# A change to a kernel

A Trainium2 kernel in raw Bass for eight cores. Each change is traced through the code before it is run; then its result is given, and at the end why.

## The inputs

From the reference program:

~~~python
D_MODEL = 1024
BATCH = 16
SEQ = 256
DEPTH = 1
DEC_BATCH = 2
DEC_SEQ = 1024
PAST_LEN = 512
GRID_W = 64
GLA_HEADS = 4
GLA_DK = 64
GLA_DV = 128
GLA_QK = GLA_HEADS * GLA_DK
GLA_WIDTH = GLA_HEADS * GLA_DV
GLA_GATE_RANK = 16
GLA_GATE_TEMP = 16.0
GLA_CHUNK = 64
DIFF_HEADS = 4
DIFF_DH = 64
DIFF_DV = 2 * DIFF_DH
DIFF_QK = DIFF_HEADS * 2 * DIFF_DH
DIFF_WIDTH = DIFF_HEADS * DIFF_DV
MIX_WIDTH = GLA_WIDTH + DIFF_WIDTH
ROPE_PAIRS = DIFF_DH // 4
ROPE_BASE = 10000.0
Q_BLOCK = 128
EPS = 1e-6
PROJ_SIZES = (GLA_QK, GLA_QK, GLA_WIDTH, GLA_GATE_RANK, GLA_GATE_RANK, DIFF_QK, DIFF_QK, DIFF_WIDTH, MIX_WIDTH)
PROJ_WIDTH = 3616
def setup_inputs(seed: int = 0) -> dict:
    key = jax.random.key(seed)
    ks = jax.random.split(key, 19)
    def nrm(k, shape, s):
        return s * jax.random.normal(k, shape, jnp.float32)
    return {
        'x_prompt': nrm(ks[0], (BATCH, SEQ, D_MODEL), 1.0),
        'x_sample': nrm(ks[1], (DEC_BATCH, DEC_SEQ, D_MODEL), 1.0),
        'cache_diff_k': nrm(ks[2], (DEC_BATCH, DEPTH, PAST_LEN, DIFF_HEADS, 2, DIFF_DH), 1.0),
        'cache_diff_v': nrm(ks[3], (DEC_BATCH, DEPTH, PAST_LEN, DIFF_HEADS, DIFF_DV), 1.0),
        'state_gla_fwd': nrm(ks[4], (DEC_BATCH, DEPTH, GLA_HEADS, GLA_DK, GLA_DV), 1.0),
        'state_gla_bwd': nrm(ks[5], (DEC_BATCH, DEPTH, GLA_HEADS, GLA_DK, GLA_DV), 1.0),
        'c': nrm(ks[6], (DEC_BATCH, D_MODEL), 1.0),
        'c_ctx': nrm(ks[7], (D_MODEL,), 1.0),
        'norm_gain': 1.0 + nrm(ks[8], (DEPTH, D_MODEL), 0.02),
        'w_mod': nrm(ks[9], (DEPTH, D_MODEL, 3 * D_MODEL), D_MODEL ** -0.5),
        'b_mod': nrm(ks[10], (DEPTH, 3 * D_MODEL), 0.02),
        'w_in': nrm(ks[11], (DEPTH, D_MODEL, PROJ_WIDTH), D_MODEL ** -0.5),
        'w_gla_alpha': nrm(ks[12], (DEPTH, 2, GLA_GATE_RANK, GLA_QK), GLA_GATE_RANK ** -0.5),
        'b_gla_alpha': 1.0 + nrm(ks[13], (DEPTH, 2, GLA_QK), 0.5),
        'diff_lambda': nrm(ks[14], (DEPTH, 4, DIFF_DH), 0.1),
        'gla_head_gain': 1.0 + nrm(ks[15], (DEPTH, GLA_DV), 0.02),
        'diff_head_gain': 1.0 + nrm(ks[16], (DEPTH, DIFF_DV), 0.02),
        'w_out': nrm(ks[17], (DEPTH, MIX_WIDTH, D_MODEL), MIX_WIDTH ** -0.5),
        'final_gain': 1.0 + nrm(ks[18], (D_MODEL,), 0.02),
    }
~~~

## The kernel

This version passes the check below. Parts that the changes do not touch are left out, as marked.

~~~python
import math
from contextlib import ExitStack
import numpy as np
import concourse.bass as bass
import concourse.mybir as mybir
from concourse.bass_utils import run_bass_kernel_spmd
F32 = mybir.dt.float32
BF16 = mybir.dt.bfloat16
AF = mybir.ActivationFunctionType
ALU = mybir.AluOpType
AX = mybir.AxisListType
N_CORES = 8
D = 1024
EPS = 1e-6
NTOK = 1536
NTILE = 12
PROJ = 3616
LAM_INIT = 0.2
SCALE_GLA = 0.125
SCALE_ATT = 0.125
C_LF01, C_LB01, C_LF16, C_LB16, C_MSF16, C_MSB16, C_ID, C_R, C_ONES, C_ONES16 = [i * 128 for i in range(10)]
C_TM = 10 * 128
NCONST = 10 * 128 + 4
M_DIR, M_DIR16, M_LR, M_SAME = 0, 6, 12, 16
NMASK = 16 + 3 * 128
SAME = {(0, 1): 0, (0, 2): 1, (1, 2): 2}
ARENA_BYTES = 207 * 1024
class Region:
    def __init__(self, arena, base, end):
        self.arena, self.base, self.cur, self.end = arena, base, base, end
# ... lines 31 to 43 left out
class Eng:
    def __init__(self, e, own):
        self.e, self.own, self.n, self.passed = e, own, 0, {}
    def wait_ge(self, sem, value):
        if value > self.passed.get(sem.name, 0):
            self.e.wait_ge(sem, value)
            self.passed[sem.name] = value
    def step(self, ins):
        ins.then_inc(self.own, 1)
        self.n += 1
        return self.n
def spread(main, side, lead=0):
    o, done = [], 0
    for n, it in enumerate(main):
        o += it
        if n >= lead:
            want = len(side) * (n - lead + 1) // (len(main) - lead)
            for s in side[done:want]:
                o += s
            done = want
    return o
def attention_steps():
    jobs = [(ci, h, p) for ci in range(3) for h in range(4) for p in range(1 if ci < 2 else 6)]
    steps = [[("qk",) + jobs[0], ("qk",) + jobs[1]]]
    for n, job in enumerate(jobs):
        st = [("qk",) + jobs[n + 2]] if n + 2 < len(jobs) else []
        st.append(("av",) + job)
        if job[2] == (0 if job[0] < 2 else 5):
            st.append(("ap",) + job[:2])
        steps.append(st)
    return steps
def work_order():
    o = []
    o += [("sq", 0), ("st", 0), ("rs", 0), ("xn", 0)] + [("md", nb) for nb in range(3)]
    o += [("sq", 1), ("st", 1), ("rs", 1), ("xn", 1), ("md", 3), ("mt",), ("h", 0), ("h", 1)]
    main = [("gq", 0, 0), ("gq", 1, 0)] + [("ab", T) for T in range(4)] + [("gq", 0, 1), ("gq", 1, 1)]
    main += [("ab", T) for T in range(4, 8)] + [("gv", T) for T in range(8)]
    main += [("ab", T) for T in range(8, 12)] + [("gv", T) for T in range(8, 12)]
    late = {("gv", 1): [("sq", 2)], ("gv", 3): [("st", 2), ("rs", 2), ("xn", 2)], ("gv", 5): [("h", 2)]}
    for T in range(12):
        after = main[main.index(("ab", T)) + 2]
        if T < 6:
            late.setdefault(after, []).insert(0, ("tr", T))
        if T % 2:
            late.setdefault(after, []).insert(0, ("lr", T // 2))
    for it in main:
        o += [it] + late.get(it, [])
    main, pend = [], []
    for h in range(4):
        main.append([("dq", h), ("rx", "q", h, 1)] + pend)
        pend = [("rr", "q", h, 1)]
    for h in range(4):
        main.append([("dk", h), ] + pend + [("rx", "k", h, 0), ("rx", "k", h, 1)])
        pend = []
        main.append([("dp", h), ("rr", "k", h, 0), ("rr", "k", h, 1)])
    side = [[("gz", u)] for u in (6, 7, 8, 0, 1)] + [[("gw", 8)], [("gz", 2)], [("gw", 7)], [("gz", 3)], [("gw", 6)], [("od",)],
            [("gz", 4)], [("gw", 0)], [("gz", 5)], [("gw", 1)], [("gw", 2)], [("gw", 3)], [("gw", 4)], [("gw", 5)]]
    o += spread(main, side)
    main = [[("G", 0, T)] for T in range(6)] + [[("dv", T)] for T in (8, 0, 9, 1, 10, 2, 11, 3, 4, 5, 6, 7)]
    main += [[("G", 1, T)] for T in range(6)]
    def post(T, half):
        return [[("hs", T, half)], [("hs", T + 1, half)], [("hp", T, half)], [("hp", T + 1, half)], [("ot", T, half)], [("ot", T + 1, half)]]
    steps = attention_steps()
    side = [[it] for it in (("gc", 0), ("gd", 0), ("gc", 1), ("oA",), ("ga", 0), ("gA", 0), ("gc", 2), ("ga", 1), ("gc", 3), ("gd", 1), ("go", 0),
                            ("ga", 2), ("gA", 1), ("hs", 0, 0), ("gc", 4), ("hs", 1, 0), ("ga", 3), ("hp", 0, 0), ("gc", 5), ("gd", 2), ("hp", 1, 0),
                            ("go", 1), ("gA", 2), ("ot", 0, 0), ("ga", 4), ("hs", 2, 0))]
    side += [steps[0], [("ot", 1, 0)], [("hs", 3, 0)], [("ga", 5)], [("hp", 2, 0)], steps[1], [("hp", 3, 0)], [("go", 2)], steps[2],
             [("ot", 2, 0)], [("hs", 4, 0)], steps[3], [("ot", 3, 0)], [("hs", 5, 0)], steps[4], [("hp", 4, 0)], steps[5], [("hp", 5, 0)], steps[6],
             [("ot", 4, 0)], steps[7], [("ot", 5, 0)], steps[8]]
    o += spread(main, side, 1)
    o += [("mr", 4), ("mr", 5)] + [("gb", i, nb) for i in range(2) for nb in range(2)]
    ends = post(0, 1) + [[("op", 0)], [("op", 1)], [("fs", 0)], [("fs", 1)], [("fn", 0)], [("fn", 1)]]
    ends += post(2, 1) + [[("op", 2)], [("op", 3)], [("fs", 2)], [("fs", 3)], [("fn", 2)], [("fn", 3)]]
    rest = steps[9:]
    for h in range(3):
        n = 6 * h + 6
        rest[n] = rest[n] + [("hs", "s", h)]
        rest[n + 1] = rest[n + 1] + [("hp", "s", h)]
        rest[n + 3] = rest[n + 3] + [("ot", "s", h)]
    o += spread(rest, ends)
    o += [("op", 4), ("op", 5), ("hs", "s", 3), ("hp", "s", 3), ("ot", "s", 3)]
    o += [("oq", 4), ("oq", 5), ("fs", 4), ("fs", 5), ("fn", 4), ("fn", 5)]
    return o
def evacuator(it):
    k = it[0]
    if k in ("rs", "gz", "gw", "gc", "gd", "od", "gb", "ot", "qk", "dv"):
        return "A"
    if k in ("ab", "gv", "gq", "tr", "dp"):
        return "A" if it[1] % 2 else "D"
    return "D"
NBANKS = {"st": 1, "mr": 1, "md": 1, "gq": 1, "ab": 1, "tr": 1, "lr": 1, "gv": 1, "dq": 2, "rr": 1, "gb": 1, "dk": 2, "dp": 1,
          "dv": 1, "G": 1, "gz": 1, "gw": 1, "gc": 1, "gd": 1, "od": 1, "gA": 2, "oA": 2, "ga": 2, "go": 2, "ot": 1, "qk": 2, "av": 2, "op": 2}
def build_program():
    nc = bass.Bass("TRN2", target_bir_lowering=False)
    def din(name, shape):
        return nc.dram_tensor(name, list(shape), F32, kind="ExternalInput").ap()
    def dout(name, shape):
        return nc.dram_tensor(name, list(shape), F32, kind="ExternalOutput").ap()
    xT_d = din("xT", [8, 128, NTOK])
    xtm_d = din("xtm", [768, D])
    cvT_d = din("cvT", [128, 8, 2])
    gainT_d = din("gainT", [128, 8])
# ... lines 146 to 169 left out
    with es:
        sems = {}
        def sem(name):
            if name not in sems:
                sems[name] = es.enter_context(nc.semaphore(name))
            return sems[name]
        P, A, V, G_, S_ = [Eng(e, sem("own_" + n)) for n, e in
                           (("pe", nc.tensor), ("act", nc.scalar), ("dve", nc.vector), ("pool", nc.gpsimd), ("sp", nc.sync))]
        ORDER = work_order()
        WHERE = {it: n for n, it in enumerate(ORDER)}
        NTH = {}
        BANKS, BEFORE, EV = {}, {}, {}
        count = {}
        held = {}
        def last_read(it):
            k = it[0]
            if k == "st":
                return WHERE[("rs", it[1])]
            if k in ("dq", "dk"):
                return WHERE[("rx", k[1], it[1], 1)]
            if k == "go":
                return WHERE[("hp", 2 * it[1] + 1, 0)]
            if k == "av":
                return WHERE[("ap",) + it[1:3]]
            if k == "md":
                return WHERE[("mt",)]
            if k == "op" and it[1] >= 4:
                return WHERE[("oq", it[1])]
            return WHERE[it]
        def free_banks(it):
            sets = [(b,) for b in range(8)] if NBANKS[it[0]] == 1 else [(b, b + 1) for b in (0, 2, 4, 6)]
            age = {c: max(last_read(held[b]) if b in held else -1 for b in c) for c in sets}
            c = min(sets, key=lambda c_: age[c_])
            if age[c] >= WHERE[it]:
                raise RuntimeError("no bank for %s" % (it,))
            return list(c)
        for it in ORDER:
            k = it[0]
            count[k] = count.get(k, 0) + 1
# ... lines 209 to 212 left out
            if k in NBANKS:
                if k == "av" and it[3] > 0:
                    BANKS[it], BEFORE[it] = BANKS[it[:3] + (0,)], []
                elif k == "md" and it[1] > 0:
                    BANKS[it], BEFORE[it] = BANKS[("md", 0)], []
                else:
# ... lines 219 to 222 left out
        for it in ORDER:
            k = it[0]
            if k == "st":
                EV[it] = EV[("rs", it[1])]
            if k == "av":
                EV[it] = EV[("ap",) + it[1:3]]
            if k in ("dq", "dk"):
                EV[it] = EV[("rx", k[1], it[1], 1)]
            if k == "go":
                EV[it] = EV[("hp", 2 * it[1] + 1, 0)]
            if k == "md":
                EV[it] = EV[("mt",)]
            if k == "op" and it[1] >= 4:
                EV[it] = EV[("oq", it[1])]
        MM = {it: (sem("mm_" + it[0]), NTH[it]) for it in ORDER if it[0] in NBANKS}
        psum = nc.alloc_psum_tensor("psb", [128, 8, 512], F32)
        banks = [psum[:, i, :] for i in range(8)]
        def psb(it, i=0):
            return banks[BANKS[it][i]]
        def psb2(it):
            return psum[:, BANKS[it][0]:BANKS[it][0] + 2, :]
        arena = nc.alloc_sbuf_tensor("arena", [128, ARENA_BYTES], mybir.dt.uint8)
# ... lines 245 to 271 left out
        def zone(n):
            r = Region(arena, z0.cur, z0.cur + n)
            z0.cur += n
            if z0.cur > ARENA_BYTES:
                raise RuntimeError("arena too small by %d" % (z0.cur - ARENA_BYTES))
            return r
        def again(z, skip=0):
            return Region(arena, z.base + skip, z.end)
# ... lines 280 to 295 left out
        woutb = t.take([128, 8, D], BF16)
# ... lines 297 to 312 left out
        E = [t.take([128, 2, 512], BF16) for _ in range(4)]
        t = again(z5, 9 * 1024)
        od2 = t.take([128, 2, 4, 128], F32)
        xt = [t.take([128, D], F32) for _ in range(2)]
# ... lines 317 to 330 left out
        oT1 = t.take([128, 6, 4, 128], BF16)
# ... lines 332 to 343 left out
        EB = [t.take([128, 2, 256], F32) for _ in range(2)]
# ... lines 345 to 368 left out
        H_ACT = [(0, 3, 6), (0, 1, 2, 3, 4, 5), (0, 1, 2, 3, 4, 5)]
        H_DONE = [(3, 5), (9, 7), (15, 9)]
        def h_chunk(e, blk, kc):
            if kc in H_ACT[blk]:
                e.wait_ge(sem("hA"), (H_DONE[blk - 1][0] if blk else 0) + H_ACT[blk].index(kc) + 1)
            else:
                e.wait_ge(sem("hD"), (H_DONE[blk - 1][1] if blk else 0) + [c_ for c_ in range(8) if c_ not in H_ACT[blk]].index(kc) + 1)
        def h_done(e, blk):
            e.wait_ge(sem("hA"), H_DONE[blk][0])
            e.wait_ge(sem("hD"), H_DONE[blk][1])
        OWN = [(0, 512), (512, 256)]
        SAMPLE = [(512, 512), (1024, 512)]
        PROMPTS = [(0, 512)]
        xT_v = xT_d.rearrange("k p t -> p k t")
        WJOBS = [("win", 512), ("win", 1056), ("win", 1568), ("win", 2592), ("win", 2080), ("win", 3104), ("mod", 4), ("mod", 5)]
        WAT = {j: i for i, j in enumerate(WJOBS)}
        def wslot(job):
            i = WAT[job]
            return wbuf[i % 3], sem("d_w%d" % (i % 3)), 16 * (i // 3 + 1)
        def last(kind, *start):
            return [it for it in ORDER if it[:1 + len(start)] == (kind,) + start][-1]
        WLAST = [last("gv"), last("dq"), last("dp"), last("G", 0), last("dv"), last("G", 1), last("mr"), last("mr")]
        WLAST[2] = max(last("dp"), last("dk"), key=lambda it: WHERE[it])
        JOBS = [it for it in ORDER if it[0] == "qk"]
        RX = [it for it in ORDER if it[0] == "rx"]
        POSTS = [it[1:] for it in ORDER if it[0] == "hs"]
        OPS = [it for it in ORDER if it[0] == "op" and it[1] < 4 or it[0] == "oq"]
        ONO = {it[1]: i + 1 for i, it in enumerate(OPS)}
        PNO = {p: i for i, p in enumerate(POSTS)}
        STORES = [it for it in ORDER if it[0] in ("dp", "dv") and it[1] < 4]
        SNO = {it: i for i, it in enumerate(STORES)}
        FIRST, FIRST_MID, SECOND, SECOND_MID = range(4)
        def gla_buffers_free(e):
            e.wait_ge(sem("ropeadd"), 12)
            e.wait_ge(*MM[last("rr")])
        def first_weights_done(e):
            e.wait_ge(*MM[last("ab")])
            e.wait_ge(*MM[last("tr")])
            e.wait_ge(*MM[last("lr")])
        def sums_done(e):
            for k_ in ("gw", "gc", "gd", "od", "oA", "gA"):
                e.wait_ge(*MM[last(k_)])
        def kblock(ci, h, kb):
            if ci < 2:
                T = 2 * ci + kb
            elif kb < 4:
                return ckT[h][:, kb * 128:(kb + 1) * 128], cv1[kb][:, h, 0:129]
            else:
                T = kb
            return dkT[:, h, T * 128:(T + 1) * 128], dv1[T][:, h, 0:129]
        def pe():
            def mm(out, lhsT, rhs, start, stop):
                return nc.tensor.matmul(out, lhsT=lhsT, rhs=rhs, start=start, stop=stop)
            def fm(it, wb, c0, ranges):
                for kc in range(8):
                    for ri, (t0, nt) in enumerate(ranges):
                        h_chunk(P, (t0 + nt - 1) // 512, kc)
                        ins = mm(psb(it, ri)[:, 0:nt], wb[:, kc, c0:c0 + 128], hT[t0 // 512][:, kc, t0 % 512:t0 % 512 + nt],
                                 kc == 0, kc == 7)
                ins.then_inc(MM[it][0], 1)
            def tm(it, wb, c0, n, T):
                for kc in range(8):
                    h_chunk(P, T // 4, kc)
                    ins = mm(psb(it)[:, 0:n], hT[T // 4][:, kc, (T % 4) * 128:(T % 4 + 1) * 128], wb[:, kc, c0:c0 + n],
                             kc == 0, kc == 7)
                ins.then_inc(MM[it][0], 1)
            ident = constb[:, C_ID:C_ID + 128]
            for it in ORDER:
                k = it[0]
                if k in NBANKS:
                    for b in BEFORE[it]:
                        P.wait_ge(*EV[b])
                if k == "st":
                    b = it[1]
                    P.wait_ge(sem("onesb"), 1)
# ... lines 444 to 492 left out
                elif k == "rr":
# ... lines 494 to 497 left out
                    P.wait_ge(sem("rxA"), n)
                    mm(psb(it)[:, 0:nt], constb[:, C_R:C_R + 128], rx[(n - 1) % 4][:, 0:nt], True, True).then_inc(MM[it][0], 1)
                elif k == "gb":
                    _, i, nb = it
                    P.wait_ge(sem("selr"), 1)
                    P.wait_ge(*EV[("mr", 5)])
                    mm(psb(it), selr[:, i, :], mrow_g[0:2, nb * 512:(nb + 1) * 512], True, True).then_inc(MM[it][0], 1)
                elif k == "gz":
                    u = it[1]
# ... lines 507 to 537 left out
                elif k == "gc":
                    T = it[1]
# ... lines 540 to 568 left out
                elif k == "gA":
# ... lines 570 to 573 left out
                    for second in range(2 if p_ < 2 else 1):
                        for d in range(2):
                            T = 2 * p_ + (d ^ second)
# ... lines 577 to 593 left out
                elif k == "ga":
                    T = it[1]
# ... lines 596 to 603 left out
                elif k == "go":
                    p_ = it[1]
                    P.wait_ge(sem("sxb"), p_ + 1)
                    for i in range(2):
                        T = 2 * p_ + i
                        P.wait_ge(*EV[("ga", T)])
                        for j in range(2):
                            for hp in range(2):
                                h = 2 * j + hp
                                ob = psb(it, hp)[:, (i * 2 + j) * 128:(i * 2 + j + 1) * 128]
                                for d in range(2):
                                    mm(ob, attm[T % 3][:, hp * 2 + j, d * 128:(d + 1) * 128], gv_tm[T][:, h * 128:(h + 1) * 128], d == 0, False)
                                ds = [d for d in range(2) if p_ == 2 or d != i]
                                for d in ds:
                                    sb_ = sxb[p_] if d != i else s_inb
                                    ins = mm(ob, qtil[T][hp * 64:(hp + 1) * 64, d, j, :], sb_[hp * 64:(hp + 1) * 64, d * 2 + j, :], False, d == ds[-1])
                    ins.then_inc(MM[it][0], 1)
                elif k == "ot":
                    n = PNO[it[1:]]
                    P.wait_ge(sem("ogb"), n + 1)
                    for h in range(2 if it[1] == "s" else 4):
                        ins = mm(psb(it)[:, h * 128:(h + 1) * 128], ogb[n % 2][:, h * 128:(h + 1) * 128], ident, True, True)
                    ins.then_inc(MM[it][0], 1)
                elif k == "qk":
                    _, ci, h, p = it
                    if ci < 2:
                        P.wait_ge(*EV[("dp", h)])
                        P.wait_ge(sem("dqp"), 4)
                    else:
                        P.wait_ge(sem("ropeadd"), 12)
                        P.wait_ge(sem("d_ck"), 64)
                    for i in range(2):
                        kap, _ = kblock(ci, h, 2 * p + i)
                        for m in range(2):
                            ins = mm(psb(it, m)[:, i * 256:(i + 1) * 256], kap[m * 64:(m + 1) * 64, :],
                                     dqT[h][m * 64:(m + 1) * 64, ci * 256:ci * 256 + 256], True, True)
                    ins.then_inc(MM[it][0], 1)
                elif k == "av":
                    _, ci, h, p = it
                    nkb = 2 if ci < 2 else 12
                    job = ("qk",) + it[1:]
                    P.wait_ge(*EV[job])
                    P.wait_ge(sem("dv1s"), NTILE)
                    if ci == 2:
                        P.wait_ge(sem("d_cv"), 64)
                        P.wait_ge(sem("cvs"), 4)
                    es_ = E[(NTH[job] - 1) % 4]
                    for i in range(2):
                        kb = 2 * p + i
                        _, vap = kblock(ci, h, kb)
                        if ci < 2 or kb >= 4:
                            P.wait_ge(*EV[("dv", 2 * ci + kb if ci < 2 else kb)])
                        for qb in range(2):
                            for m in range(2):
                                ins = nc.tensor.matmul(psb(it, qb)[:, m * 129:(m + 1) * 129], lhsT=es_[:, m, i * 256 + qb * 128:i * 256 + (qb + 1) * 128], rhs=vap,
                                                       start=(kb == 0 and m == 0), stop=(kb == nkb - 1 and m == 1), skip_group_check=True)
                    ins.then_inc(MM[it][0], 1)
                elif k == "op":
                    T = it[1]
                    P.wait_ge(sem("d_wout"), 32)
                    P.wait_ge(*EV[("ot", T, 0)])
                    if T < 4:
                        P.wait_ge(*EV[("ot", T, 1)])
                    for nb in range(2):
                        for mc in range(8 if T < 4 else 7):
                            if T >= 4 and mc >= 4:
                                P.wait_ge(*EV[("ot", "s", mc - 4)])
                            o_ = oT0[T][:, mc, :] if mc < 4 else oT1[:, T, mc - 4, :]
                            ins = mm(psb(it, nb), o_, woutb[:, mc, nb * 512:(nb + 1) * 512], mc == 0, mc == 7)
                        if T < 4:
                            ins.then_inc(sem("op_done"), 1)
                elif k == "oq":
                    T = it[1]
                    P.wait_ge(*EV[("ot", "s", 3)])
                    for nb in range(2):
                        mm(psb(("op", T), nb), oT1[:, T, 3, :], woutb[:, 7, nb * 512:(nb + 1) * 512], False, True).then_inc(sem("op_done"), 1)
        def act():
            a = nc.scalar
            A.wait_ge(sem("d_small"), 48)
            a.activation(out=cs, in_=cvT, func=AF.Silu).then_inc(sem("cs"), 1)
            for it in ORDER:
                k = it[0]
                mine = evacuator(it) == "A"
                if k in NBANKS and mine:
                    A.wait_ge(*MM[it])
                if k == "sq":
                    b = it[1]
                    if b >= 2:
                        A.wait_ge(*MM[("st", b - 2)])
                    for hf in range(2):
                        A.wait_ge(sem("d_x%d%d" % (b, hf)), 16)
                        k1 = 4 + 2 * hf
                        a.activation(out=sqb[b % 2][:, hf * 4:k1, :], in_=xu[b][:, hf * 4:k1, :], func=AF.Square).then_inc(sem("sqA"), 1)
                elif k == "rs":
                    b = it[1]
                    A.wait_ge(*MM[("st", b)])
                    A.wait_ge(sem("epsb"), 1)
                    a.activation(out=rs1[b % 2], in_=psb(("st", b)), func=AF.Ln, bias=epsb, scale=1.0 / D).then_inc(EV[it][0], 1)
                    A.wait_ge(*EV[it])
                    if b >= 2:
# ... lines 704 to 720 left out
                elif k == "ab" and mine:
                    T = it[1]
# ... lines 723 to 730 left out
                elif k == "tr" and mine:
                    T = it[1]
# ... lines 733 to 749 left out
                elif k in ("dp", "dv") and mine:
                    T = it[1]
# ... lines 752 to 792 left out
                elif k == "hs":
# ... lines 794 to 799 left out
                    if T == "s":
                        A.wait_ge(sem("od"), NTH[("ap", 2, half)])
                        ins = a.activation(out=junk2[i][:, 0:256].rearrange("p (t v) -> p t v", t=2), in_=od[2][:, :, half, :], func=AF.Square, scale=128.0 ** -0.5)
                    elif half == 0:
                        A.wait_ge(*MM[("go", T // 2)])
                        jv = junk2[i].rearrange("p (j hp v) -> p hp j v", hp=2, j=2)
                        ov = psb2(("go", T // 2))[:, :, T % 2 * 256:T % 2 * 256 + 256].rearrange("p hp (j v) -> p hp j v", j=2)
# ... lines 807 to 811 left out
                elif k == "ot":
                    _, T, half = it
                    pv = psb(it).rearrange("p (h t) -> p h t", h=4)
                    if T == "s":
                        a.copy(out=oT1[:, 4:6, half, :], in_=pv[:, 0:2, :]).then_inc(EV[it][0], 1)
                    elif half == 0:
                        A.wait_ge(sem("khat"), 9)
                        a.copy(out=oT0[T], in_=pv).then_inc(EV[it][0], 1)
                    else:
                        A.wait_ge(*MM[("go", 2)])
                        a.copy(out=oT1[:, T], in_=pv).then_inc(EV[it][0], 1)
                elif k == "qk":
                    n = NTH[it] - 1
# ... lines 825 to 829 left out
                elif k == "fs":
                    T = it[1]
                    A.wait_ge(sem("yadd"), NTH[it])
                    A.wait_ge(*MM[("go", 2)])
                    if NTH[it] > 1:
                        A.wait_ge(sem("fsq"), NTH[it] - 1)
# ... lines 836 to 838 left out
        def dve():
# ... lines 840 to 842 left out
            for it in ORDER:
# ... lines 844 to 847 left out
                if k == "sq":
                    b = it[1]
                    if b >= 2:
                        V.wait_ge(*MM[("st", b - 2)])
                    V.wait_ge(sem("d_x%d1" % b), 16)
                    v.tensor_tensor(out=sqb[b % 2][:, 6:8, :], in0=xu[b][:, 6:8, :], in1=xu[b][:, 6:8, :], op=ALU.mult).then_inc(sem("sqD"), 1)
# ... lines 854 to 918 left out
                elif k == "ab" and mine:
                    T = it[1]
# ... lines 921 to 928 left out
                elif k == "tr" and mine:
                    T = it[1]
# ... lines 931 to 967 left out
                elif k == "dp" and mine:
                    T = it[1]
# ... lines 970 to 990 left out
                elif k == "gc":
                    T = it[1]
# ... lines 993 to 998 left out
                elif k == "ga":
                    T = it[1]
                    av, pv = attm[T % 3], psb2(it).rearrange("p b (j c) -> p (b j) c", j=2)
                    V.wait_ge(sem("attm0"), 3)
                    if T >= 3:
                        V.wait_ge(*MM[("go", (T - 3) // 2)])
                    for r0, c0 in ((0, 0), (64, 64)):
                        ins = v.tensor_tensor(out=av[r0:r0 + 64, :, c0:c0 + 192], in0=pv[r0:r0 + 64, :, c0:c0 + 192],
# ... lines 1007 to 1027 left out
                    def by(kind):
                        return dd[p_][:, kind, :].unsqueeze(2).to_broadcast([128, 4, 128])
# ... lines 1030 to 1055 left out
                elif k == "hp":
                    _, T, half = it
                    n = PNO[(T, half)]
                    i = n % 2
                    V.wait_ge(sem("rsh"), n + 1)
                    if T == "s":
                        V.wait_ge(sem("od"), NTH[("ap", 2, half)])
                        ins = v.tensor_tensor(out=on1[i][:, 0:2, :], in0=od[2][:, :, half, :], in1=rsh[i][:, 0:2].unsqueeze(2).to_broadcast([128, 2, 128]), op=ALU.mult)
                    elif half == 0:
                        V.wait_ge(sem("hsq"), PNO[(T | 1, 0)] + 1)
                        ov = on1[i].rearrange("p (j hp) v -> p hp j v", hp=2)
                        rv = rsh[i].rearrange("p (j hp) -> p hp j", hp=2)
                        pv = psb2(("go", T // 2))[:, :, T % 2 * 256:T % 2 * 256 + 256].rearrange("p hp (j v) -> p hp j v", j=2)
                        ins = v.tensor_tensor(out=ov, in0=pv, in1=rv.unsqueeze(3).to_broadcast([128, 2, 2, 128]), op=ALU.mult)
                    else:
                        V.wait_ge(sem("od"), NTH[("ap", T // 2, 3)])
                        ins = v.tensor_tensor(out=on1[i], in0=od[T // 2][:, T % 2], in1=rsh[i].unsqueeze(2).to_broadcast([128, 4, 128]), op=ALU.mult)
                    ins.then_inc(EV[it][0], 1)
                    V.wait_ge(*EV[it])
                    if n >= 2:
                        V.wait_ge(*MM[("ot",) + POSTS[n - 2]])
                    if T == "s":
                        V.wait_ge(sem("G"), 12)
                        v.tensor_tensor(out=ogb[i][:, 0:256].rearrange("p (t v) -> p t v", t=2), in0=on1[i][:, 0:2, :],
                                        in1=Gt[:, 4:6, 512 + half * 128:640 + half * 128], op=ALU.mult).then_inc(sem("ogb"), 1)
                    else:
                        V.wait_ge(sem("G"), NTH[("G", half, T)])
                        v.tensor_tensor(out=ogb[i], in0=on1[i].rearrange("p h v -> p (h v)"), in1=Gt[:, T, half * 512:(half + 1) * 512],
                                        op=ALU.mult).then_inc(sem("ogb"), 1)
                elif k == "ap":
                    _, ci, h = it
                    n = NTH[it] - 1
                    job = ("av", ci, h, 0 if ci < 2 else 5)
                    V.wait_ge(*MM[job])
                    V.wait_ge(sem("kt"), 6)
                    if ci == 2:
                        V.wait_ge(*MM[("go", 2)])
                    V.wait_ge(sem("nlam"), 1)
                    ov = psb2(job)[:, :, 0:258].rearrange("p q (m c) -> p q m c", m=2)
                    r4 = rr[n % 2].rearrange("p (q m) -> p q m", q=2)
                    c = V.step(v.reciprocal(out=r4.unsqueeze(3), in_=ov[:, :, :, 128:129]))
                    V.wait_ge(V.own, c)
                    v.tensor_tensor(out=t1, in0=ov[:, :, :, 0:128], in1=r4.unsqueeze(3).to_broadcast([128, 2, 2, 128]),
                                    op=ALU.mult).then_inc(EV[it][0], 1)
                    V.wait_ge(*EV[it])
                    v.scalar_tensor_tensor(out=od[ci][:, :, h, :], in0=t1[:, :, 1], scalar=nlam, in1=t1[:, :, 0], op0=ALU.mult,
                                           op1=ALU.add).then_inc(sem("od"), 1)
                elif k == "oq" or k == "op" and it[1] < 4:
                    T = it[1]
                    n = ONO[T]
                    ii = 0 if T < 4 else 1
                    V.wait_ge(*MM[last("G")])
                    if n > 2:
                        V.wait_ge(sem("d_y%d" % (T % 2)), 16 * ((n - 1) // 2))
                    V.wait_ge(*EV[("gb", 1, 1)])
                    for nb in range(2):
                        V.wait_ge(sem("op_done"), 2 * (n - 1) + nb + 1)
                        ins = v.tensor_tensor(out=xn[T % 2][:, nb * 512:(nb + 1) * 512], in0=psb(("op", T), nb), in1=gt_bc[ii][:, nb * 512:(nb + 1) * 512],
                                              op=ALU.mult)
                    ins.then_inc(EV[it][0], 1)
                    V.wait_ge(*EV[it])
                    V.wait_ge(sem("d_xt%d" % (T % 2)), 16 * ((n + 1) // 2))
                    v.tensor_tensor(out=xn[T % 2], in0=xn[T % 2], in1=xt[T % 2], op=ALU.add).then_inc(sem("yadd"), 1)
                elif k == "fn":
                    T = it[1]
# ... lines 1121 to 1123 left out
        def pool():
            p = nc.gpsimd
            def load_weights(i):
                job = WJOBS[i]
                buf, s, _ = wslot(job)
                if i >= 3:
                    G_.wait_ge(*MM[WLAST[i - 3]])
                c0 = job[1] if job[0] == "win" else job[1] * 512
                src = win_d if job[0] == "win" else wmod_d
                p.dma_start(out=buf, in_=src[:, c0:c0 + 512].rearrange("(k p) n -> p k n", p=128)).then_inc(s, 16)
# ... lines 1134 to 1148 left out
            for it in ORDER:
# ... lines 1150 to 1164 left out
                elif k == "gc":
                    T = it[1]
                    n = NTH[it]
                    G_.wait_ge(*EV[it])
                    if n > 2:
                        G_.wait_ge(*MM[("ga", T - 2)])
                    G_.wait_ge(*EV[("tr", 4)])
                    G_.wait_ge(*EV[("tr", 5)])
# ... lines 1173 to 1179 left out
                    p.tensor_tensor(out=g_, in0=g_, in1=hg[:, nb:nb + 1, :].to_broadcast([128, 4, 128]), op=ALU.mult).then_inc(sem("G"), 1)
                elif k == "hs":
# ... lines 1182 to 1185 left out
                    if n >= 2:
                        G_.wait_ge(EV[("hp",) + POSTS[n - 2]][0], EV[("hp",) + POSTS[n - 2]][1])
                    c = G_.step(p.tensor_scalar(out=ssq[i], in0=ssq[i], scalar1=EPS, scalar2=None, op0=ALU.add))
                    G_.wait_ge(G_.own, c)
                    p.tensor_tensor(out=rsh[i], in0=ssq[i], in1=mhalf, op=ALU.pow).then_inc(sem("rsh"), 1)
                elif k == "fs":
                    T = it[1]
# ... lines 1193 to 1201 left out
                if it == ("dv", 11):
                    G_.wait_ge(*MM[it])
                    for h in range(4):
                        p.dma_start(out=ckT[h], in_=ckT_d[h]).then_inc(sem("d_ck"), 16)
                    for t_ in range(4):
                        p.memset(cv1[t_][:, :, 128:130], 1.0).then_inc(sem("cvs"), 1)
# ... lines 1208 to 1213 left out
        def sp():
            q = nc.sync
            def load_x(b):
                for hf in range(2):
                    q.dma_start(out=xu[b][:, hf * 4:(hf + 1) * 4, :], in_=xT_v[:, hf * 4:(hf + 1) * 4, b * 512:(b + 1) * 512]).then_inc(sem("d_x%d%d" % (b, hf)), 16)
# ... lines 1219 to 1222 left out
            q.dma_start(out=mask, in_=mask_d[:, 0:16]).then_inc(sem("d_mask"), 16)
            S_.wait_ge(sem("d_wm1"), 16)
            load_x(1)
            h_done(S_, 0)
            S_.wait_ge(*wslot(WJOBS[0])[1:])
            load_x(2)
            q.dma_start(out=hg, in_=hgain_d.rearrange("(a v) -> a v", a=2).partition_broadcast(128)).then_inc(sem("d_hg"), 16)
            q.dma_start(out=dlam, in_=dlam_d.partition_broadcast(128)).then_inc(sem("d_dlam"), 16)
            h_done(S_, 1)
            q.dma_start(out=rcos, in_=cos_d).then_inc(sem("d_rope"), 16)
            q.dma_start(out=rsin, in_=sin_d).then_inc(sem("d_rope"), 16)
            for it in ORDER:
                k = it[0]
                if it in SNO:
                    T = it[1]
                    n = SNO[it]
                    S_.wait_ge(*EV[it])
                    dst = ndk_d if k == "dp" else ndv_d
                    q.dma_start(out=dst[T * 128:(T + 1) * 128, :], in_=ostage[n % 2]).then_inc(sem("d_os%d" % (n % 2)), 16)
                elif it == last("gw"):
                    S_.wait_ge(*MM[("od",)])
                    for u in range(6, 9):
                        S_.wait_ge(*MM[("gw", u)])
                    q.dma_start(out=s0, in_=s0_d.rearrange("p (c v) -> p c v", c=4)).then_inc(sem("d_s0"), 16)
                elif k == "gA" and it[1] < 2:
                    S_.wait_ge(*EV[it])
                    q.dma_start(out=ns_d[it[1]], in_=sx[it[1]].rearrange("p c v -> p (c v)")).then_inc(sem("d_ns"), 16)
                elif k == "mr" and it[1] == 4:
                    sums_done(S_)
                    S_.wait_ge(*EV[("oA",)])
                    q.dma_start(out=bmod_g, in_=bmod_d.partition_broadcast(2)).then_inc(sem("d_bmod"), 16)
                    S_.wait_ge(*MM[("go", 2)])
                    S_.wait_ge(sem("d_ns"), 32)
                    q.dma_start(out=fgain, in_=fgain_d.partition_broadcast(128)).then_inc(sem("d_fg"), 16)
                    for T in range(2):
                        q.dma_start(out=xt[T], in_=xtm_d[T * 128:(T + 1) * 128, :]).then_inc(sem("d_xt%d" % T), 16)
                elif k == "op" and it[1] < 4:
                    T = it[1]
                    S_.wait_ge(sem("yadd"), ONO[T])
                    q.dma_start(out=xt[T % 2], in_=xtm_d[(T + 2) * 128:(T + 3) * 128, :]).then_inc(sem("d_xt%d" % (T % 2)), 16)
                elif k == "fn":
                    T = it[1]
                    S_.wait_ge(sem("yn"), NTH[it])
                    dst = yp_d[T * 128:(T + 1) * 128, :] if T < 4 else ys_d[(T - 4) * 128:(T - 3) * 128, :]
                    q.dma_start(out=dst, in_=xn[T % 2]).then_inc(sem("d_y%d" % (T % 2)), 16)
            for T in range(2):
                S_.wait_ge(sem("d_y%d" % T), 48)
            S_.wait_ge(sem("d_ns"), 32)
            for n in range(2):
                S_.wait_ge(sem("d_os%d" % n), 64)
        pe()
        act()
# ... lines 1275 to 1278 left out
def _consts():
# ... lines 1280 to 1290 left out
    R = np.zeros((128, 128), np.float32)
# ... lines 1292 to 1317 left out
def make_in_maps(x_prompt, x_sample, cache_diff_k, cache_diff_v, state_gla_fwd, state_gla_bwd, c, c_ctx,
# ... lines 1319 to 1336 left out
    for j in range(N_CORES):
# ... lines 1338 to 1341 left out
        X = np.concatenate([x_prompt[2 * j], x_prompt[2 * j + 1], x_sample[b][tok]], axis=0)
# ... lines 1343 to 1382 left out
_NC_CACHE = {}
def kernel(**inputs):
    maps = make_in_maps(**inputs)
    if "nc" not in _NC_CACHE:
        _NC_CACHE["nc"] = build_program()
    nc = _NC_CACHE["nc"]
    res = run_bass_kernel_spmd(nc, maps, core_ids=list(range(N_CORES)))
    return assemble(res.results)
~~~

## The check

Each version is built for the chip and then run in the instruction-level simulator with its race detector on. The run must end, and the outputs must be finite and agree with the reference within bounds. A version can fail by a data race, a semaphore race, a deadlock, NaN or inf, wrong values, a read of memory that it has not written, or a refusal by the build. The simulator fills memory that was never written with NaN and refuses most reads of bytes that still belong to an earlier tile.

## Change 1, to the kernel above

~~~diff
--- before.py
+++ after.py
@@ -63,7 +63,7 @@
             done = want
     return o
 def attention_steps():
-    jobs = [(ci, h, p) for ci in range(3) for h in range(4) for p in range(1 if ci < 2 else 6)]
+    jobs = [(ci, h, p) for ci in (2, 0, 1) for h in range(4) for p in range(1 if ci < 2 else 6)]
     steps = [[("qk",) + jobs[0], ("qk",) + jobs[1]]]
     for n, job in enumerate(jobs):
         st = [("qk",) + jobs[n + 2]] if n + 2 < len(jobs) else []
@@ -100,29 +100,29 @@
             [("gz", 4)], [("gw", 0)], [("gz", 5)], [("gw", 1)], [("gw", 2)], [("gw", 3)], [("gw", 4)], [("gw", 5)]]
     o += spread(main, side)
     main = [[("G", 0, T)] for T in range(6)] + [[("dv", T)] for T in (8, 0, 9, 1, 10, 2, 11, 3, 4, 5, 6, 7)]
-    main += [[("G", 1, T)] for T in range(6)]
-    def post(T, half):
-        return [[("hs", T, half)], [("hs", T + 1, half)], [("hp", T, half)], [("hp", T + 1, half)], [("ot", T, half)], [("ot", T + 1, half)]]
-    steps = attention_steps()
     side = [[it] for it in (("gc", 0), ("gd", 0), ("gc", 1), ("oA",), ("ga", 0), ("gA", 0), ("gc", 2), ("ga", 1), ("gc", 3), ("gd", 1), ("go", 0),
                             ("ga", 2), ("gA", 1), ("hs", 0, 0), ("gc", 4), ("hs", 1, 0), ("ga", 3), ("hp", 0, 0), ("gc", 5), ("gd", 2), ("hp", 1, 0),
-                            ("go", 1), ("gA", 2), ("ot", 0, 0), ("ga", 4), ("hs", 2, 0))]
-    side += [steps[0], [("ot", 1, 0)], [("hs", 3, 0)], [("ga", 5)], [("hp", 2, 0)], steps[1], [("hp", 3, 0)], [("go", 2)], steps[2],
-             [("ot", 2, 0)], [("hs", 4, 0)], steps[3], [("ot", 3, 0)], [("hs", 5, 0)], steps[4], [("hp", 4, 0)], steps[5], [("hp", 5, 0)], steps[6],
-             [("ot", 4, 0)], steps[7], [("ot", 5, 0)], steps[8]]
+                            ("go", 1), ("gA", 2), ("ot", 0, 0), ("ga", 4), ("hs", 2, 0), ("ot", 1, 0), ("hs", 3, 0), ("ga", 5), ("hp", 2, 0),
+                            ("hp", 3, 0), ("go", 2), ("ot", 2, 0), ("hs", 4, 0), ("ot", 3, 0), ("hs", 5, 0), ("hp", 4, 0), ("hp", 5, 0),
+                            ("ot", 4, 0), ("ot", 5, 0))]
     o += spread(main, side, 1)
-    o += [("mr", 4), ("mr", 5)] + [("gb", i, nb) for i in range(2) for nb in range(2)]
-    ends = post(0, 1) + [[("op", 0)], [("op", 1)], [("fs", 0)], [("fs", 1)], [("fn", 0)], [("fn", 1)]]
-    ends += post(2, 1) + [[("op", 2)], [("op", 3)], [("fs", 2)], [("fs", 3)], [("fn", 2)], [("fn", 3)]]
-    rest = steps[9:]
-    for h in range(3):
+    steps = attention_steps()
+    for n, it in enumerate([("G", 1, T) for T in (4, 5, 0, 1, 2, 3)] + [("mr", 4), ("mr", 5)] + [("gb", i, nb) for i in range(2) for nb in range(2)]):
+        steps[1 + 2 * n if n < 6 else 6 + n].append(it)
+    for h in range(4):
         n = 6 * h + 6
-        rest[n] = rest[n] + [("hs", "s", h)]
-        rest[n + 1] = rest[n + 1] + [("hp", "s", h)]
-        rest[n + 3] = rest[n + 3] + [("ot", "s", h)]
-    o += spread(rest, ends)
-    o += [("op", 4), ("op", 5), ("hs", "s", 3), ("hp", "s", 3), ("ot", "s", 3)]
-    o += [("oq", 4), ("oq", 5), ("fs", 4), ("fs", 5), ("fn", 4), ("fn", 5)]
+        steps[n].append(("hs", "s", h))
+        steps[n + 1].append(("hp", "s", h))
+        steps[n + 3].append(("ot", "s", h))
+    steps[28] += [("op", 4)]
+    steps[29] += [("hs", 0, 1)]
+    steps[30] += [("op", 5), ("hs", 1, 1), ("fs", 4)]
+    steps[31] += [("hp", 0, 1), ("fs", 5)]
+    steps[32] += [("hp", 1, 1), ("ot", 0, 1), ("fn", 4)]
+    for st in steps:
+        o += st
+    o += [("hs", 2, 1), ("hs", 3, 1), ("ot", 1, 1), ("fn", 5), ("op", 0), ("hp", 2, 1), ("fs", 0), ("hp", 3, 1), ("op", 1), ("ot", 2, 1), ("ot", 3, 1),
+          ("fn", 0), ("fs", 1), ("op", 2), ("fn", 1), ("fs", 2), ("op", 3), ("fn", 2), ("fs", 3), ("fn", 3)]
     return o
 def evacuator(it):
     k = it[0]
@@ -193,8 +193,6 @@
                 return WHERE[("ap",) + it[1:3]]
             if k == "md":
                 return WHERE[("mt",)]
-            if k == "op" and it[1] >= 4:
-                return WHERE[("oq", it[1])]
             return WHERE[it]
         def free_banks(it):
             sets = [(b,) for b in range(8)] if NBANKS[it[0]] == 1 else [(b, b + 1) for b in (0, 2, 4, 6)]
@@ -232,8 +230,6 @@
                 EV[it] = EV[("hp", 2 * it[1] + 1, 0)]
             if k == "md":
                 EV[it] = EV[("mt",)]
-            if k == "op" and it[1] >= 4:
-                EV[it] = EV[("oq", it[1])]
         MM = {it: (sem("mm_" + it[0]), NTH[it]) for it in ORDER if it[0] in NBANKS}
         psum = nc.alloc_psum_tensor("psb", [128, 8, 512], F32)
         banks = [psum[:, i, :] for i in range(8)]
@@ -392,7 +388,7 @@
         JOBS = [it for it in ORDER if it[0] == "qk"]
         RX = [it for it in ORDER if it[0] == "rx"]
         POSTS = [it[1:] for it in ORDER if it[0] == "hs"]
-        OPS = [it for it in ORDER if it[0] == "op" and it[1] < 4 or it[0] == "oq"]
+        OPS = [it for it in ORDER if it[0] == "op"]
         ONO = {it[1]: i + 1 for i, it in enumerate(OPS)}
         PNO = {p: i for i, p in enumerate(POSTS)}
         STORES = [it for it in ORDER if it[0] in ("dp", "dv") and it[1] < 4]
@@ -408,6 +404,8 @@
         def sums_done(e):
             for k_ in ("gw", "gc", "gd", "od", "oA", "gA"):
                 e.wait_ge(*MM[last(k_)])
+        def block_of(ci, p, i):
+            return 2 * p + i if ci < 2 else (2 * p + 4 + i) % 12
         def kblock(ci, h, kb):
             if ci < 2:
                 T = 2 * ci + kb
@@ -631,32 +629,33 @@
                         P.wait_ge(sem("dqp"), 4)
                     else:
                         P.wait_ge(sem("ropeadd"), 12)
-                        P.wait_ge(sem("d_ck"), 64)
+                        if p >= 4:
+                            P.wait_ge(sem("d_ck"), 64)
                     for i in range(2):
-                        kap, _ = kblock(ci, h, 2 * p + i)
+                        kap, _ = kblock(ci, h, block_of(ci, p, i))
                         for m in range(2):
                             ins = mm(psb(it, m)[:, i * 256:(i + 1) * 256], kap[m * 64:(m + 1) * 64, :],
                                      dqT[h][m * 64:(m + 1) * 64, ci * 256:ci * 256 + 256], True, True)
                     ins.then_inc(MM[it][0], 1)
                 elif k == "av":
                     _, ci, h, p = it
-                    nkb = 2 if ci < 2 else 12
+                    n_p = 1 if ci < 2 else 6
                     job = ("qk",) + it[1:]
                     P.wait_ge(*EV[job])
                     P.wait_ge(sem("dv1s"), NTILE)
-                    if ci == 2:
+                    if ci == 2 and p >= 4:
                         P.wait_ge(sem("d_cv"), 64)
                         P.wait_ge(sem("cvs"), 4)
                     es_ = E[(NTH[job] - 1) % 4]
                     for i in range(2):
-                        kb = 2 * p + i
+                        kb = block_of(ci, p, i)
                         _, vap = kblock(ci, h, kb)
                         if ci < 2 or kb >= 4:
                             P.wait_ge(*EV[("dv", 2 * ci + kb if ci < 2 else kb)])
                         for qb in range(2):
                             for m in range(2):
                                 ins = nc.tensor.matmul(psb(it, qb)[:, m * 129:(m + 1) * 129], lhsT=es_[:, m, i * 256 + qb * 128:i * 256 + (qb + 1) * 128], rhs=vap,
-                                                       start=(kb == 0 and m == 0), stop=(kb == nkb - 1 and m == 1), skip_group_check=True)
+                                                       start=(p == 0 and i == 0 and m == 0), stop=(p == n_p - 1 and i == 1 and m == 1), skip_group_check=True)
                     ins.then_inc(MM[it][0], 1)
                 elif k == "op":
                     T = it[1]
@@ -664,19 +663,13 @@
                     P.wait_ge(*EV[("ot", T, 0)])
                     if T < 4:
                         P.wait_ge(*EV[("ot", T, 1)])
+                    else:
+                        P.wait_ge(*EV[("ot", "s", 3)])
                     for nb in range(2):
-                        for mc in range(8 if T < 4 else 7):
-                            if T >= 4 and mc >= 4:
-                                P.wait_ge(*EV[("ot", "s", mc - 4)])
+                        for mc in range(8):
                             o_ = oT0[T][:, mc, :] if mc < 4 else oT1[:, T, mc - 4, :]
                             ins = mm(psb(it, nb), o_, woutb[:, mc, nb * 512:(nb + 1) * 512], mc == 0, mc == 7)
-                        if T < 4:
-                            ins.then_inc(sem("op_done"), 1)
-                elif k == "oq":
-                    T = it[1]
-                    P.wait_ge(*EV[("ot", "s", 3)])
-                    for nb in range(2):
-                        mm(psb(("op", T), nb), oT1[:, T, 3, :], woutb[:, 7, nb * 512:(nb + 1) * 512], False, True).then_inc(sem("op_done"), 1)
+                        ins.then_inc(sem("op_done"), 1)
         def act():
             a = nc.scalar
             A.wait_ge(sem("d_small"), 48)
@@ -1075,7 +1068,7 @@
                     if n >= 2:
                         V.wait_ge(*MM[("ot",) + POSTS[n - 2]])
                     if T == "s":
-                        V.wait_ge(sem("G"), 12)
+                        V.wait_ge(sem("G"), max(NTH[("G", 1, T_)] for T_ in (4, 5)))
                         v.tensor_tensor(out=ogb[i][:, 0:256].rearrange("p (t v) -> p t v", t=2), in0=on1[i][:, 0:2, :],
                                         in1=Gt[:, 4:6, 512 + half * 128:640 + half * 128], op=ALU.mult).then_inc(sem("ogb"), 1)
                     else:
@@ -1100,7 +1093,7 @@
                     V.wait_ge(*EV[it])
                     v.scalar_tensor_tensor(out=od[ci][:, :, h, :], in0=t1[:, :, 1], scalar=nlam, in1=t1[:, :, 0], op0=ALU.mult,
                                            op1=ALU.add).then_inc(sem("od"), 1)
-                elif k == "oq" or k == "op" and it[1] < 4:
+                elif k == "op":
                     T = it[1]
                     n = ONO[T]
                     ii = 0 if T < 4 else 1
@@ -1254,12 +1247,13 @@
                     S_.wait_ge(*MM[("go", 2)])
                     S_.wait_ge(sem("d_ns"), 32)
                     q.dma_start(out=fgain, in_=fgain_d.partition_broadcast(128)).then_inc(sem("d_fg"), 16)
-                    for T in range(2):
-                        q.dma_start(out=xt[T], in_=xtm_d[T * 128:(T + 1) * 128, :]).then_inc(sem("d_xt%d" % T), 16)
-                elif k == "op" and it[1] < 4:
-                    T = it[1]
-                    S_.wait_ge(sem("yadd"), ONO[T])
-                    q.dma_start(out=xt[T % 2], in_=xtm_d[(T + 2) * 128:(T + 3) * 128, :]).then_inc(sem("d_xt%d" % (T % 2)), 16)
+                    for _, T in OPS[0:2]:
+                        q.dma_start(out=xt[T % 2], in_=xtm_d[T * 128:(T + 1) * 128, :]).then_inc(sem("d_xt%d" % (T % 2)), 16)
+                elif k == "op" and ONO[it[1]] <= 4:
+                    n = ONO[it[1]]
+                    T = OPS[n + 1][1]
+                    S_.wait_ge(sem("yadd"), n)
+                    q.dma_start(out=xt[T % 2], in_=xtm_d[T * 128:(T + 1) * 128, :]).then_inc(sem("d_xt%d" % (T % 2)), 16)
                 elif k == "fn":
                     T = it[1]
                     S_.wait_ge(sem("yn"), NTH[it])
~~~

### Trace

**Step 1. Hunks.**
- `attention_steps`: sample jobs (`ci == 2`) now come first.
- `work_order`: attention leaves the GLA phase. `G 1`, `mr` and `gb` are hung on `steps[...]`, `op 4/5` become whole items, and `oq` goes.
- `last_read` and `EV`: the `oq` redirects go.
- `OPS`: all six `op` items.
- `block_of`: sample key blocks rotated by 4.
- PE `qk`/`av`: `d_ck`, `d_cv` and `cvs` waits only at `p >= 4`; new start/stop terms.
- PE `op`: eight `mc` for every T, `op_done` twice per T.
- DVE `hp` "s": `G` threshold from `NTH`. DVE `op`: all T.
- SP: `xt` loads follow `OPS`.

**Step 2. Step indices.** There are 24 + 4 + 4 = 32 jobs, so `steps` has indices 0 to 32, and `av` of job n is in `steps[n+1]`. `ap (2,h)` follows job 6h+5, in step 6h+6: 6, 12, 18, 24. `steps[n].append(("hs","s",h))` lands behind it; `hp` is in 7, 13, 19, 25 and `ot` in 9, 15, 21, 27. `ap (0,3)` is in step 28 and `ap (1,3)` in 32. `hs 0,1` (29), `hs 1,1` (30) and `hs 2,1` (after the loop) follow their producers. `op 4` is appended to step 28, after `ot s 3`. `G 1` sits in steps 1, 3, 5, 7, 9, 11, `mr` in 12 and 13, `gb` in 14 to 17. Every printed consumer follows its producer in `ORDER`.

**Step 3. Does the new spread starve anything?** `main` has 18 entries and `side` 45, lead 1. After main 5 only 45·5//17 = 13 side items are out, while `hp 0,0` is the 18th, so all of `G 0` precedes it. At n = 17 all 45 are out. Side order holds: `hp 0` after `hs 1`, `hp 2` after `hs 3`, `hp 4` after `hs 5`, as `PNO[(T | 1, 0)] + 1` requires. `go 1` follows `hp 1,0`, and `go 2` follows `hp 3,0`. Each engine walks `ORDER`, so these waits point backwards and form no cycle.

**Step 4. Banks.** `go` is held to its odd `hp`, but all three are finished before attention. In the steps, one `av` pair lives until `ap`; `qk` and single-bank items age at their own position. At least three pairs are eligible whenever a new pair is sought, so `age[c] >= WHERE[it]` does not raise. An `op` bank is now read by its own DVE item; the next holder's `BEFORE` waits on `EV[op]`, incremented by `ins.then_inc(EV[it][0], 1)`. Dropping the redirects matches this.

**Step 5. Key rotation and PSUM flags.** `(2p+4+i) % 12` gives 4,5 at p=0; 10,11 at p=3; 0,1 at p=4; 2,3 at p=5. All twelve blocks occur once. Blocks 0 to 3 read `ckT` and `cv1`, exactly where the three waits remain. `kblock` maps 4 to 11 onto T 4 to 11, covered by `ropeadd` 12 and the `dv` waits.

Was the old `kb == 0` start needed? With rotation it would come late; the new condition is `p == 0 and i == 0 and m == 0`, once per `qb` bank. The m=1 columns then find their bits cleared and overwrite, disjoint columns of one bank. The Trainium skill's PSUM page permits this: `first_mm` on the first matmul there only, later groups overwriting. No other `start` follows; the order of added keys does not alter the softmax sums. For a prompt `n_p` is 1, and the start and stop are right.

**Step 6. Counters.** `G`: the first six are `G 0`, then (1,4) and (1,5) are 7 and 8, so `hp s` waits 8. Pool increments in `ORDER`, so 8 means both are scaled. `hp 0,1` waits `NTH` 9. `od`: sample 1 to 4, prompts 5 to 12; `hs s` and `hp` use `NTH`. ACT's half-1 `hs` wait is left out, so no guess is made.

**Step 7. Two-slot post buffers.** `POSTS` is six half-0 tiles, s0 to s3, then (0..3, 1): numbers 0 to 13. `hp` and `ot` run in the same order. `hs 2,1` (12) needs `hp` 10 = (0,1), step 31; `hs 3,1` (13) needs (1,1), step 32. `hp 2,1` needs `ot 0,1` (step 32), and `hp 3,1` needs `ot 1,1`, printed before it. No overtaking.

**Step 8. Lost ordering on `oT1`?** `ot s 0` now precedes every half-1 `ot`, yet its branch has no wait on `go 2`, whereas the half-1 branch has `A.wait_ge(*MM[("go", 2)])`. Could ACT overwrite operands still read by `go 2`? ACT executed `hs 4,0` earlier, with `A.wait_ge(*MM[("go", T // 2)])`, T//2 = 2. That same-queue wait closes it.

For `od[0]`, `ap` with `ci < 2` lacks the `go 2` wait, but DVE has already passed it at `ap (2,0)`. `xn` waits on `MM[last("G")]`, now (1,3), step 11, later in PE order than every `dv`.

**Step 9. Output pipeline.** `OPS` is 4, 5, 0, 1, 2, 3. First `xt` loads: T 4 in slot 0, T 5 in slot 1. SP at n=1 to 4 loads 0, 1, 2, 3 after `yadd` n, so parity alternates. DVE requires `d_xt` 16, 16, 32, 32, 48, 48; the first two loads are issued at `mr 4`, the other four two `op`s earlier. `xtm_d` has 768 rows, enough for six tiles.

`xn` reuse: `op 0` and `op 1` need 16 on `d_y`, from `fn 4`/`fn 5`, ordered ahead; `op 2` needs 32 from `fn 0`, before it; `op 3` needs `fn 1`, before it. SP meets `op 0`, `op 1`, `fn 0`, `op 2` in that order, each waiting on past items. `op_done` goes two per `op`, in PE order: `2*(n-1)+nb+1` runs 1 to 12. `fs` n follows `yadd` n, with both orders 4, 5, 0, 1, 2, 3. Final `d_y` is 48 per slot.

**Step 10. Full-width `op 4`.** It reads `oT1[:, 4, 0..3]`; `EV[("ot","s",3)]` covers all four since ACT increments in order, and `EV[("ot",4,0)]` covers `oT0`. `mc` 0 to 7 is one group per bank.

**Step 11. Prolonged lifetimes.** Prompt parts of `dqT`, `dkT` and `dv1` now live until step 32. Printed writes to `ckT` and `cv1` wait only on `dv 11`; the earlier order also read the prompt operands after that point. The `woutb` load's waits and the placements are left out, as are lines 825 to 829 for `E`; no fault can be drawn from them.

**Step 12. Weighing.** No printed line yields a race, a cycle or a wrong threshold. The riskiest new access is the early `ot s` write of `oT1`, closed by ACT's `go 2` wait in `hs 4,0`. The residual risk is aliasing in unseen placements. The forecast is a pass.

Verdict before the run: it passes the check (chance of passing: 79 in 100).

### Result

The version passed the check.

## Why change 1 passed

A near version deadlocked:

~~~text
DeadlockException: Deadlock detected!
simulate(): machine quiescent with 5 timeline(s) still parked — deadlock:
  Core 0: DVE waits for PL, PL waits for DVE.
  Core 0: DVE is stuck at I-2876 (EventSemaphore, just before kernel.py:1072): G (Sem244) is 10 and must be >= 12. PL I-3230 (TensorTensor, kernel.py:1173) would add 1, but comes 1 instruction after I-3229, where PL is stuck; 1 more instruction would add to it.
  Core 0: PL is stuck at I-3229 (EventSemaphore, just before kernel.py:1173): ev_GD (Sem130) is 10 and must be >= 11. DVE I-2880 (TensorScalarPtr, kernel.py:974) would add 1, but comes 4 instructions after I-2876, where DVE is stuck; 1 more instruction would add to it.
[cut]
~~~

From that version to this one:

~~~diff
--- before.py
+++ after.py
@@ -108,5 +108,5 @@
     o += spread(main, side, 1)
     steps = attention_steps()
-    for n, it in enumerate([("G", 1, T) for T in range(6)] + [("mr", 4), ("mr", 5)] + [("gb", i, nb) for i in range(2) for nb in range(2)]):
+    for n, it in enumerate([("G", 1, T) for T in (4, 5, 0, 1, 2, 3)] + [("mr", 4), ("mr", 5)] + [("gb", i, nb) for i in range(2) for nb in range(2)]):
         steps[1 + 2 * n if n < 6 else 6 + n].append(it)
     for h in range(4):
@@ -1069,5 +1069,5 @@
                         V.wait_ge(*MM[("ot",) + POSTS[n - 2]])
                     if T == "s":
-                        V.wait_ge(sem("G"), 12)
+                        V.wait_ge(sem("G"), max(NTH[("G", 1, T_)] for T_ in (4, 5)))
                         v.tensor_tensor(out=ogb[i][:, 0:256].rearrange("p (t v) -> p t v", t=2), in0=on1[i][:, 0:2, :],
                                         in1=Gt[:, 4:6, 512 + half * 128:640 + half * 128], op=ALU.mult).then_inc(sem("ogb"), 1)
~~~

The weak place is `("hp", "s", 0)`, which `steps[n + 1].append(("hp", "s", h))` puts in step 7, while the six `("G", 1, T)` items are spread over steps 1, 3, 5, 7, 9 and 11. In each step's list `G` is appended first, so ten `G` items precede that `hp` in `ORDER`: six with half 0, four with half 1.

The near version waits there for 12. DVE stops at I-2876 with `G` at 10. Pool, which raises `G`, stops at I-3229 waiting for ev_GD to reach 11. The DVE instruction that would raise it, I-2880, comes 4 instructions after I-2876. Each engine walks `ORDER` in program order, so neither can move.

The multiplication reads only `Gt[:, 4:6, ...]`, tiles 4 and 5. This version does those first, `for T in (4, 5, 0, 1, 2, 3)`, giving counts 7 and 8 in steps 1 and 3, and waits for `max(NTH[("G", 1, T_)] for T_ in (4, 5))`, which is 8. Both producers precede step 7.

The wait for 12 was harmless in the original kernel, because all `G 1` items were in the `spread` ahead of the first sample post item. The rule, from the code and the message: an in-order engine must not wait for a count that its own later instruction has to feed.

On a chip. No chip run of this version is shown, and a pass in the simulator leaves that open.

The trace in hindsight. The forecast was right. Steps 2 and 6 decided it: `G 1` in steps 1 to 11 in order, `hp` "s" from step 7, and the threshold 8 instead of 12. The trace never asked what 12 would do, and step 12 ranked the `oT1` write as riskiest instead.

Step 3 is false: "`side` 45" should be 40 (11 + 10 + 9 + 8 + 2), so "45·5//17 = 13" should be 40·5//17 = 11, and "all 45 are out" should be all 40. Its conclusion stands, since `hp 0,0` is the 18th.

Step 4 relied on the left-out lines that build `BEFORE`. Step 11 left buffer placements open; the pass shows no fault there in the simulator. Two smaller slips change nothing: in step 9, SP does not wait at `op 2`, whose `ONO` is 5 and whose branch asks for at most 4; and in step 11, the last `qk`, of job 31, stands in step 30, so `dqT` and `dkT` are read until step 30 and only `dv1` until step 32.

To carry over. When work is moved later in a shared in-order item list, recount each semaphore threshold at its new position. A wait should count only producers placed no later in that list, not the final total.
